# A change to a kernel

A Trainium2 kernel in raw Bass. Each change is traced through the code before it is run; then its result is given, and at the end why.

## The inputs

From the reference program:

~~~python
D_MODEL = 1024
BATCH = 1
SEQ = 256
DEPTH = 2
N_MEM = 256
D_MIX = D_MODEL
CONV_HEADS = 4
CONV_DIM = D_MIX // 4
CONV_WIDTH = 3
REC_HEADS = 4
REC_DIM = D_MIX // 2
REC_HEAD_DIM = REC_DIM // REC_HEADS
REC_EXPAND = 128
REC_FDIM = REC_HEADS * REC_EXPAND
CHUNK = 64
POOL_DIM = D_MIX - CONV_DIM - REC_DIM
POOL_WINDOWS = (2, 4, 8, 16)
POOL_GROUP = POOL_DIM // len(POOL_WINDOWS)
D_IN = 3 * CONV_DIM + 2 * REC_FDIM + 2 * REC_DIM + POOL_DIM
CA_HEADS = 4
CA_HEAD_DIM = D_MODEL // CA_HEADS
D_FF = 2816
ALPHA = (2.0 * DEPTH) ** 0.25
BETA = (8.0 * DEPTH) ** -0.25
LN_EPS = 1e-5
RMS_EPS = 1e-6
DEPTH_2 = 1
PLE_DIM = 256
LRU_WIDTH = D_MODEL
LRU_BLOCKS = 8
LRU_BLOCK = LRU_WIDTH // LRU_BLOCKS
CONV_WIDTH_2 = 4
LRU_C = 8.0
LRU_A_MIN = 0.9
LRU_A_MAX = 0.999
GLA_HEADS = 4
GLA_DK = D_MODEL // 2 // GLA_HEADS
GLA_DV = D_MODEL // GLA_HEADS
GLA_RANK = 16
GLA_TAU = 16.0
GLA_CHUNK = 64
N_EXPERTS = 32
TOP_K = 4
D_FF_2 = D_MODEL
SWIGLU_LIMIT = 7.0
SWIGLU_ALPHA = 1.702
def setup_inputs(seed=0):
    out = dict(first_inputs(seed))
    for name, value in second_inputs(seed + 1).items():
        if name != "x":
            out[name + "_2"] = value
    return out
def setup_inputs(seed=0):
    import zlib
    import numpy as np
    out = dict(_drawn_inputs(seed))
    spreads = {}
    factors = {'rec_norm_g': 4.74,
     'pool_scale': 3.691,
     'ln2_g_2': 8.66,
     'ln2_b_2': 8.146,
     'w_ple_gate_2': 23.656,
     'b_ple_gate_2': 200.0,
     'p_2': 5.97,
     'w_ple_2': 5.932}
    for name, (base, spread) in spreads.items():
        noise = np.random.default_rng([zlib.crc32(name.encode()), seed]).standard_normal(out[name].shape)
        drawn = base * np.exp(spread * noise) if base else spread * noise
        out[name] = __import__('jax').numpy.asarray(drawn.astype(out[name].dtype))
    for name, factor in factors.items():
        out[name] = (out[name] * factor).astype(out[name].dtype)
    return out
~~~

## The kernel

This version passes the check below. Parts that the changes do not touch are left out, as marked.

~~~python
from contextlib import ExitStack, contextmanager
import numpy as np
# ... lines 3 to 8 stand in the diff
AX = mybir.AxisListType
P = 128
T = 256
TT = T // P
D = 1024
DT = D // P
LAYERS = 2
FF = 2816
CH = 256
NCH = FF // CH
RING = 12
SLOT = 2048
ALPHA = (2.0 * LAYERS) ** 0.25
# ... lines 22 to 31 left out
COLS2 = [("rec_lb", 8), ("rec_norm_g", 8), ("conv_w", 12), ("pool_scale", 4), ("conv_w_2", 32),
         ("conv_b_2", 8), ("lru_b_r_2", 8), ("lru_b_i_2", 8), ("lru_lambda_2", 8),
         ("gla_b_gate_2", 4), ("gla_norm_g_2", 2)]
COLS3 = [("ln1_g_2", 8), ("ln1_b_2", 8), ("ln2_g_2", 8), ("ln2_b_2", 8)]
Q, K, PR, SU, FQ, FK, AA, AX_, V, Y = 0, 1024, 2048, 3072, 4096, 5120, 6144, 7168, 7680, 9728
MEMT, KT, VM, CC, UP = 11776, 13824, 15872, 17920, 18432
# ... lines 38 to 43 stand in the diff
        self.place, self.per = {}, {}
        self.old_place, self.old_per = None, None
        self.slots = {}
        self.iters = {}
    def turn(self):
        self.old_place, self.old_per = self.place, self.per
        self.place, self.per = {}, {}
class Line:
    def __init__(self, book, sem, key, unit=1):
        self.book, self.sem, self.key, self.unit = book, sem, key, unit
        self.n, self.loops = 0, []
    def add(self, name):
        self.n += 1
        assert (self.key, name) not in self.book.place, (self.key, name)
        self.book.place[self.key, name] = (self.n, tuple(self.loops))
        return self.sem
    def at(self, name, plus=0, **iters):
        if self.book.old_place is None:
            return 1
        n, loops = self.book.old_place[self.key, name]
        v = plus + n
        for loop in loops:
            per = self.book.old_per[self.key, loop]
            it = iters[loop] if loop in iters else self.book.iters[loop]
            if per and not (isinstance(it, int) and it == 0):
                v = v + it * per
        return v * self.unit
@contextmanager
def counted(book, eng, name, n, lines, also=None):
    start = [ln.n for ln in lines]
    for ln in lines:
        ln.loops.append(name)
    with eng.Fori(0, n) as it:
        book.iters[name] = it
        if also:
            book.iters[also] = it
        yield it
    del book.iters[name]
    for ln, s in zip(lines, start):
        ln.loops.pop()
        ln.book.per[ln.key, name] = ln.n - s
        ln.n = s + (ln.n - s) * n
class Fork:
    def __init__(self, book, eng, name, lines):
        self.book, self.eng, self.name, self.lines = book, eng, name, lines
        self.start = [ln.n for ln in lines]
        self.most = list(self.start)
    def end(self, branch, offset):
        for i, ln in enumerate(self.lines):
            self.book.place[ln.key, (self.name, branch)] = (ln.n, ())
            if self.book.old_place is not None:
                ends = [self.book.old_place[ln.key, (self.name, b)][0] for b in ("few", "many")]
# ... lines 96 to 102 left out
        for ln, n in zip(self.lines, self.most):
            ln.n = n
def program(nc, book, a):
    book.iters = {}
    with ExitStack() as ctx:
        def sb(name, shape, dt=F32):
# ... lines 109 to 119 stand in the diff
        cols = sb("cols", [P, 3, P])
        cnt = sb("cnt", [P, 2, 17])
        wpool = sb("wpool", [P, 2, P])
        lbt = sb("lbt", [P, 2, 8])
        sp8 = sb("sp8", [P, 2, 8])
        stat = sb("stat", [P, TT, 2, 6])
        mv = sb("mv", [P, TT, 2])
        rstd = sb("rstd", [P, TT])
        small = sb("small", [P, 64])
        most = sb("most", [P, 1], mybir.dt.int32)
        taps = sb("taps", [P, 6])
        epsc = sb("epsc", [P, 3])
        smax = sb("smax", [P, HEADS, TT])
        ssum = sb("ssum", [P, HEADS, TT])
        brout = sb("brout", [1, 32])
        ps = ctx.enter_context(nc.psum_tensor("ps", [P, 8, 512], F32))
        loaded = [line(f"loaded{s}", 16) for s in range(RING)]
        used = [line(f"used{s}") for s in range(RING)]
        emptied = [line(f"emptied{b}") for b in range(8)]
        pe_full = line("pe_full")
# ... lines 140 to 145 stand in the diff
        prm = line("param_loads", 16)
        out_done = line("out_done", 16)
        passed = ctx.enter_context(nc.semaphore("passed"))
        slot_of = book.slots
        def w(off, size, shape=None, **kw):
            v = work[:, off:off + size]
            return v.rearrange(shape, **kw) if shape else v
        qT = w(Q, 1024, "p (g t) -> p g t", g=4)
        kT_ = w(K, 1024, "p (g t) -> p g t", g=4)
        pr = w(PR, 1024, "p (g t) -> p g t", g=4)
        su = w(SU, 1024, "p (g t) -> p g t", g=4)
        fq = w(FQ, 1024)
        fk = w(FK, 1024)
        attn = w(AA, 1024, "p (t h s) -> p t h s", t=TT, h=HEADS)
        cross = w(AX_, 512, "p (h s) -> p h s", h=HEADS)
        yT = w(Y, 2048, "p (g t) -> p g t", g=8)
# ... lines 162 to 167 stand in the diff
                for nm, rows in group:
                    if nm == name:
                        if isinstance(i, int):
                            return cols[:, b, at + i:at + i + n]
                        return cols[:, b, bass.ds(i + at, n)]
                    at += rows
        def key(tag, what, c):
            return (tag, what, c)
        def obank(tag, j):
            return (2, 3)[j] if tag == "r" else (2, 3, 4, 5)[j]
        def slot_used(eng, name, plus=0, **iters):
            s = slot_of[name]
            eng.wait_ge(used[s].sem, used[s].at(name, plus + 1, **iters))
# ... lines 181 to 184 left out
        def _(sp):
            def once(dst, src):
                sp.dma_start(dst, src).then_inc(first.add(first.n), 16)
            once(ident[:], a["c_ident"])
            once(h[:], a["x"].rearrange("a (t p) n -> p (a t) n", p=P))
            once(w(KT, 2048, "p (t n) -> p t n", t=TT), a["mem"].rearrange("a (t p) n -> p (a t) n", p=P))
# ... lines 191 to 194 left out
            sp.wait_ge(first.sem, 16 * 6)
            def load(name, src, shape, part=P, **kw):
# ... lines 197 to 207 left out
                sp.wait_ge(used[s].sem, used[s].at(name))
                plain(sp)
                sp.dma_start(dst, src).then_inc(loaded[s].sem, 16)
# ... lines 211 to 216 left out
            def ln_params(name, g, b, i):
# ... lines 218 to 223 left out
                sp.wait_ge(used[s].sem, used[s].at(name))
                plain(sp)
                for half, x in enumerate((g, b)):
                    sp.dma_start(ring[:, s, half * D:half * D + D],
                                 x[bass.ds(i, 1) if not isinstance(i, int) else slice(i, i + 1), :]
                                 .to_broadcast([P, D])).then_inc(loaded[s].sem, 16)
# ... lines 230 to 335 left out
        def _(pe):
            for s in range(RING):
                pe.sem_inc(used[s].sem, 1)
            for b in range(8):
                pe.sem_inc(emptied[b].sem, 1)
            def open_bank(b, name):
                emptied[b].add(name)
                pe.wait_ge(emptied[b].sem, emptied[b].at(name))
            def arrived(name, plus=0):
                s = slot_of[name]
                pe.wait_ge(loaded[s].sem, loaded[s].at(name, plus))
                return s
            def by_columns(name, bank, x, content=None):
                open_bank(bank, content or name)
                s = arrived(name)
                for pt in range(2):
                    for k in range(DT):
                        mm = pe.matmul(ps[:, bank, pt * T:pt * T + T],
                                       ring[:, s, k * CH + pt * P:k * CH + pt * P + P], x[:, k, :],
                                       start=(k == 0), stop=(k == DT - 1))
                mm.then_inc(used[s].sem, 1)
            def by_rows(name, lhs, is_first, is_last, plus=0):
                s = arrived(name, plus)
                for kk in range(2):
                    for t in range(TT):
                        for half in range(2):
                            mm = pe.matmul(ps[:, 4 + 2 * t + half, :], lhs(kk, t),
# ... lines 363 to 376 stand in the diff
                                mm = pe.matmul(ps[:, 4 + 2 * t + half, :], lhs(kk, t),
                                               ring[:, slots[i], kk * D + half * 512:kk * D + half * 512 + 512],
                                               start=False, stop=(i == 1 and kk == 1))
                        if t == 1:
                            mm.then_inc(used[slots[i]].sem, 1)
                    if t == 0:
                        mm.then_inc(pe_full.add(("t0", tag)), 1)
            def open_acc(name):
                for b in range(4, 8):
                    open_bank(b, name)
            def transposes(tag, src, ready):
                for t in range(TT):
                    ready(t)
                    for j in range(4):
                        if t == 0:
                            open_bank(j, ("T", tag))
# ... lines 393 to 396 left out
                mm.then_inc(pe_full.add(("T", tag)), 1)
            def all_copied(tag):
                for j in range(4):
                    pe.wait_ge(emptied[j].sem, emptied[j].at(("T", tag), 1))
            def after_ln(tag):
                def ready(t):
                    pe.wait_ge(dve_done.sem, dve_done.at(("hn", tag, t)))
# ... lines 404 to 437 stand in the diff
                else:
                    kk, qq = fk, fq
                    pe.wait_ge(dve_done.sem, dve_done.at(("F", tag, lv)))
                if lv == 8:
                    open_bank(6, ("A", tag, lv, 0))
# ... lines 443 to 445 left out
                    mm.then_inc(pe_full.add(("A", tag, lv, 0)), 1)
                    return
                for t in range(TT):
                    b = (6 if lv % 2 == 0 else 2) + t
                    open_bank(b, ("A", tag, lv, t))
# ... lines 451 to 454 left out
                    mm.then_inc(pe_full.add(("A", tag, lv, t)), 1)
            def outputs(tag, units, vals):
                per = units // HEADS
                pe.wait_ge(dve_done.sem, dve_done.at(("attn", tag)))
                for j in range(units // 2):
# ... lines 460 to 470 left out
                    mm.then_inc(pe_full.add(("O", tag, j)), 1)
            pe.wait_ge(first.sem, 16 * 6)
# ... lines 473 to 475 left out
            pe.wait_ge(prm.sem, prm.at("rows"))
# ... lines 477 to 479 left out
            mm.then_inc(pe_full.add("params"), 1)
            with counted(book, pe, "L", LAYERS, emptied + [pe_full]) as L:
# ... lines 482 to 490 left out
                pe.wait_ge(dve_done.sem, dve_done.at(("k", "r")))
# ... lines 492 to 500 left out
                for j in range(2):
# ... lines 502 to 507 left out
                    mm.then_inc(used[s].sem, 1)
# ... lines 509 to 514 left out
                pe.wait_ge(prm.sem, prm.at(("wpool", 3)))
# ... lines 516 to 519 left out
                mm.then_inc(pe_full.add("pool"), 1)
# ... lines 521 to 528 left out
                for j in range(2):
                    open_bank(j, ("ms", "r", j))
                    pe.wait_ge(act_done.sem, act_done.at(("sq", "r", j)))
                    pe.matmul(ps[:, j, :], ones[:], work[:, PR + 512 * j:PR + 512 * j + 512], start=True, stop=True)\
                        .then_inc(pe_full.add(("ms", "r", j)), 1)
# ... lines 534 to 540 left out
                last_rows(1, [(f"wo{j}", lambda kk, t, k0=k0: yT[:, k0 + kk, t * P:t * P + P],
                               lambda j=j: pe.wait_ge(dve_done.sem, dve_done.at(("y", "r", j - 2))))
                              for j, k0 in ((2, 2), (3, 4))])
                after_ln(1)
                def scores(hd):
# ... lines 546 to 553 left out
                    mm.then_inc(pe_full.add(("sc", hd)), 1)
                def weighted(hd):
                    pe.wait_ge(dve_done.sem, dve_done.at(("p", hd)))
# ... lines 557 to 562 left out
                    mm.then_inc(pe_full.add(("pT", hd)), 1)
# ... lines 564 to 571 left out
                    mm.then_inc(pe_full.add(("co", hd)), 1)
# ... lines 573 to 606 left out
            mm.then_inc(used[s].sem, 1)
# ... lines 608 to 612 left out
            for j in range(2):
# ... lines 614 to 618 left out
                if j == 0:
                    mm.then_inc(pe_full.add(("zg", 0)), 1)
            mm.then_inc(used[s].sem, 1)
            pe.wait_ge(dve_done.sem, dve_done.at("xc"))
            for which in ("r", "i"):
                s = arrived("lru" + which)
                for j in range(4):
# ... lines 626 to 631 left out
                    if j < 3:
                        mm.then_inc(pe_full.add(("lru", which, j)), 1)
                mm.then_inc(used[s].sem, 1)
# ... lines 635 to 651 left out
            for j in range(2):
                open_bank(j, ("ms", "g", j))
                for hh in range(2):
                    pe.wait_ge(act_done.sem, act_done.at(("sq", "g", 2 * j + hh)))
# ... lines 656 to 659 left out
                mm.then_inc(pe_full.add(("ms", "g", j)), 1)
            open_acc("w2o")
            for j in range(2):
                pe.wait_ge(dve_done.sem, dve_done.at(("y", "g", j)))
                by_rows(f"w2o{j}", lambda kk, t: yT[:, 2 * j + kk, t * P:t * P + P], j == 0, False)
            last_rows("A", [(f"w2o{j}", lambda kk, t, j=j: yT[:, 2 * j + kk, t * P:t * P + P],
                             lambda j=j: pe.wait_ge(dve_done.sem, dve_done.at(("y", "g", j)))) for j in (2, 3)])
# ... lines 667 to 674 left out
            mm.then_inc(used[s].sem, 1)
# ... lines 676 to 679 left out
            mm.then_inc(used[s].sem, 1)
            open_bank(2, "gT")
            pe.wait_ge(dve_done.sem, dve_done.at("gates"))
            for t in range(TT):
                mm = pe.transpose(ps[0:32, 2, t * P:t * P + P], work[:, GATES + t * 32:GATES + t * 32 + 32], ident[:])
            mm.then_inc(pe_full.add("gT"), 1)
# ... lines 686 to 692 left out
            mm.then_inc(used[s].sem, 1)
# ... lines 694 to 701 left out
            mm.then_inc(pe_full.add("pos"), 1)
            def gather(name):
# ... lines 704 to 708 left out
                mm.then_inc(pe_full.add(name), 1)
            def combine(name):
# ... lines 711 to 716 left out
                mm.then_inc(pe_full.add(name), 1)
            def few():
# ... lines 719 to 721 left out
                with counted(book, pe, "few", EXPERTS, emptied + [pe_full], "e") as e:
                    def gate_up(x):
                        open_bank(x, ("gu", x))
                        if x == 0:
                            pe.wait_ge(emptied[2].sem, emptied[2].at("xg"))
                        for j in (2 * x, 2 * x + 1):
                            pair = [arrived(("moe", what, j)) for what in "gu"]
                            for k in range(DT):
                                for lo, s in zip((0, CAP), pair):
                                    mm = pe.matmul(ps[lo:lo + CAP, x, j % 2 * CH:j % 2 * CH + CH],
                                                   work[:, XG + k * CAP:XG + k * CAP + CAP],
                                                   ring[:, s, k * CH:k * CH + CH],
                                                   start=(k == 0), stop=(k == DT - 1))
                                    if k == DT - 1:
                                        mm.then_inc(used[s].sem, 1)
                    def turned(x):
# ... lines 738 to 742 left out
                        mm.then_inc(pe_full.add(("gut", x)), 1)
# ... lines 744 to 753 left out
                    mm.then_inc(pe_full.add("GT"), 1)
                    open_bank(3, "y")
                    for j in range(4):
                        if j % 2 == 0:
                            pe.wait_ge(dve_done.sem, dve_done.at(("few", j // 2)))
# ... lines 759 to 766 left out
                        mm.then_inc(used[s].sem, 1)
                pe.wait_ge(emptied[3].sem, emptied[3].at("y", 1, few=EXPERTS - 1))
                combine("last")
            def many():
                with counted(book, pe, "many", EXPERTS, emptied + [pe_full], "e") as e:
                    def gate_up(j):
                        by_columns(("moe", "g", j), 2 * (j % 2), hT, ("all", "g", j))
                        by_columns(("moe", "u", j), 2 * (j % 2) + 1, hT, ("all", "u", j))
                    def down(j):
                        pe.wait_ge(dve_done.sem, dve_done.at(("act", j)))
                        by_rows(("moe", "d", j), lambda kk, t: work[:, ACTT + (2 * j + kk) * T + t * P:ACTT + (2 * j + kk) * T + t * P + P],
                                j == 0, j == 3)
# ... lines 779 to 787 left out
            pe.wait_ge(dve_done.sem, dve_done.at("most"))
# ... lines 789 to 804 left out
            mm.then_inc(used[s].sem, 1)
# ... lines 806 to 813 left out
            mm.then_inc(used[s].sem, 1)
# ... lines 815 to 825 left out
            mm.then_inc(used[s].sem, 1)
        @block.scalar
        def _(act):
            def done(ins, name):
                ins.then_inc(act_done.add(name), 1)
            def mine(name):
                act.wait_ge(act_done.sem, act_done.at(name))
            def copy_out(name, bank, dst, full):
                full()
                nc.scalar.copy(dst, ps[:, bank, :]).then_inc(emptied[bank].sem, 1)
            def pe_group(name):
                act.wait_ge(pe_full.sem, pe_full.at(name))
            def row(name, b, at):
# ... lines 839 to 841 left out
                act.dma_start(work[at:at + v.shape[0], Y + b * P:Y + b * P + P], v)\
                    .then_inc(prm.add("rows" if name == "ln2_b_2" else ("row", name)), 16)
            for b, group in enumerate((COLS1, COLS2, COLS3)):
# ... lines 845 to 848 left out
            def evac_T(tag, gname=None, i=None, dst=None):
                pe_group(("T", tag))
                for k in range(4):
                    bank = ps[:, k // 2, (k % 2) * T:(k % 2) * T + T]
                    if gname is None:
                        ins = nc.scalar.copy(dst[:, k, :], bank)
                    else:
                        ins = nc.scalar.activation(dst[:, k, :], bank, ACT.Identity,
                                                   bias=col(gname[1], i + k), scale=col(gname[0], i + k))
                    if k % 2:
                        ins.then_inc(emptied[k // 2].sem, 1)
            def ln(tag, gname, i):
                for t in range(TT):
                    act.wait_ge(dve_done.sem, dve_done.at(("var", tag, t)))
                    done(nc.scalar.activation(rstd[:, t:t + 1], mv[:, t, 1:2], ACT.Sqrt, bias=epsc[:, 0:1]),
# ... lines 864 to 879 stand in the diff
                    done(nc.scalar.activation(work[:, PR + 512 * j:PR + 512 * j + 512], ps[:, obank(tag, j), :],
                                              ACT.Square), ("sq", tag, j))
            def roots(tag, n, eps):
                for j in range(2):
                    pe_group(("ms", tag, j))
                    nc.scalar.activation(work[:, Q + 512 * j:Q + 512 * j + 512], ps[:, j, :], ACT.Sqrt,
                                         bias=epsc[:, eps:eps + 1], scale=1.0 / n).then_inc(emptied[j].sem, 1)
            evac_T("x", dst=hT)
# ... lines 888 to 890 left out
            nc.scalar.copy(flat[:, 0:230], ps[:, 0, 0:230])
            nc.scalar.copy(flat[:, 256:288], ps[:, 0, 256:288]).then_inc(emptied[0].sem, 1)
            act.wait_ge(emptied[0].sem, emptied[0].at("params", 1))
            done(nc.scalar.activation(small[:, 0:8], col("lru_lambda_2", 0, 8), ACT.Abs), "abs")
            mine("abs")
            done(nc.scalar.activation(small[:, 8:16], small[:, 0:8], ACT.Exp, scale=-1.0), "lexp")
            mine("lexp")
# ... lines 898 to 904 stand in the diff
                                  a["pool_w"].rearrange("l g c d -> c (l g) d")[:, bass.ds(L * 4 + g, 1), :]
                                  .rearrange("c a d -> c (a d)")).then_inc(prm.add(("wpool", g)), 16)
                ffn("f1")
                ln(0, ("ln_g", "ln_b"), L * 32)
                for j in range(2):
                    slot_used(act, f"rf{j}")
                    nc.scalar.activation(work[:, FQ + 512 * j:FQ + 512 * j + 512], ps[:, j, :], ACT.Sigmoid)\
                        .then_inc(emptied[j].sem, 1)
                for j in range(2):
                    copy_out(None, 2 + j, work[:, Q + 512 * j:Q + 512 * j + 512], lambda: slot_used(act, f"rq{j}"))
                copy_out(None, 0, w(CC, 512), lambda: slot_used(act, "cc"))
                slot_used(act, "cb")
                act.wait_ge(emptied[1].sem, emptied[1].at("ch", 1))
                nc.scalar.copy(w(CC, 512), ps[:, 0, :]).then_inc(emptied[0].sem, 1)
                slot_used(act, "pu")
                nc.scalar.copy(w(PU, 544, "p (g t) -> p g t", g=2)[:, :, 16:272],
                               ps[:, 1, :].rearrange("p (g t) -> p g t", g=2)).then_inc(emptied[1].sem, 1)
                slot_used(act, "ri1")
                for t in range(TT):
                    nc.scalar.copy(work[:, V + 512 * t:V + 512 * t + 512], ps[:, 4 + t, :])\
                        .then_inc(emptied[4 + t].sem, 1)
                for j in range(4):
                    copy_out(None, j % 2, work[:, KT + 512 * j:KT + 512 * j + 512], lambda: slot_used(act, f"ck{j}"))
# ... lines 928 to 932 left out
                for b in range(4, 8):
                    t, half = (b - 4) // 2, b % 2
                    nc.scalar.copy(valm[:, t, half * 512:half * 512 + 512], ps[:, b, :]).then_inc(emptied[b].sem, 1)
# ... lines 936 to 944 left out
                def expo(hd):
                    b = hd % 2
                    act.wait_ge(dve_done.sem, dve_done.at(("nm", hd)))
# ... lines 948 to 982 left out
            nc.scalar.copy(work[0:16, FQ:FQ + T], ps[0:16, 0, 0:T]).then_inc(emptied[0].sem, 1)
# ... lines 984 to 1000 left out
            act.wait_ge(dve_done.sem, dve_done.at("logsig"))
# ... lines 1002 to 1024 left out
            act.wait_ge(dve_done.sem, dve_done.at("ratio"))
            done(nc.scalar.activation(w(TH, 2048), w(TH, 2048), ACT.Sqrt, scale=2.0), "mult")
            act.wait_ge(h_ready.sem, h_ready.at(("h", 3), L=LAYERS - 1))
# ... lines 1028 to 1032 left out
            for j in range(4):
# ... lines 1034 to 1036 left out
                if j == 0:
                    act.wait_ge(dve_done.sem, dve_done.at("scan"))
                nc.scalar.activation(work[:, TH + 512 * (j % 2):TH + 512 * (j % 2) + 512], ps[:, j % 2, :],
                                     ACT.Sigmoid).then_inc(emptied[j % 2].sem, 1)
            for nm, fn in (("ga", ACT.Gelu_apprx_tanh), ("ma", ACT.Sigmoid)):
                if nm == "ma":
                    squares("g", 8)
                for j in range(4):
                    slot_used(act, f"{nm}{j}")
                    if j >= 2:
                        act.wait_ge(dve_done.sem, dve_done.at((nm, j - 2)))
                    elif nm == "ma":
                        act.wait_ge(dve_done.sem, dve_done.at(("ga", 2 + j)))
# ... lines 1050 to 1053 left out
            act.wait_ge(dve_done.sem, dve_done.at("rmax"))
# ... lines 1055 to 1060 left out
            nc.scalar.copy(w(BUP, 512), ps[:, 1, :]).then_inc(emptied[1].sem, 1)
            pe_group("gT")
            nc.scalar.copy(work[0:32, GT:GT + T], ps[0:32, 2, 0:T]).then_inc(emptied[2].sem, 1)
            def few():
                copy_out(None, 2, w(XG, 512), lambda: pe_group("xg0"))
                with counted(book, act, "few", EXPERTS, [act_done], "e") as e:
# ... lines 1067 to 1069 left out
                    for x in range(2):
                        act.wait_ge(dve_done.sem, dve_done.at(("gh", x)))
# ... lines 1072 to 1074 left out
                    nc.scalar.copy(w(GGT, 256), ps[:, 2, 0:256]).then_inc(emptied[2].sem, 1)
# ... lines 1076 to 1083 left out
            act.wait_ge(dve_done.sem, dve_done.at("most"))
# ... lines 1085 to 1094 left out
            nc.scalar.copy(w(FQ, 512), ps[:, 0, :]).then_inc(emptied[0].sem, 1)
# ... lines 1096 to 1102 left out
            for t in range(TT):
                act.wait_ge(dve_done.sem, dve_done.at(("out", t)))
# ... lines 1105 to 1108 left out
        def _(dve):
            v = nc.vector
            links = [0]
            def done(ins, name):
                ins.then_inc(dve_done.add(name), 1)
            def link(ins):
                links[0] += 1
                name = ("link", links[0])
                ins.then_inc(dve_done.add(name), 1)
                dve.wait_ge(dve_done.sem, dve_done.at(name))
            def mine(name):
                dve.wait_ge(dve_done.sem, dve_done.at(name))
            def pe_group(name):
                dve.wait_ge(pe_full.sem, pe_full.at(name))
            def bank_empty(b, name, **iters):
                dve.wait_ge(emptied[b].sem, emptied[b].at(name, 1, **iters))
            def evac_T(tag, gname=None, i=None, dst=None):
                pe_group(("T", tag))
                for k in range(4, 8):
                    bank = ps[:, k // 2, (k % 2) * T:(k % 2) * T + T]
# ... lines 1129 to 1135 left out
            def ln(tag, gname, i, alpha, full, banked=True):
                dve.wait_ge(h_ready.sem, h_ready.at(("h", tag), -1))
                for t in range(TT):
# ... lines 1139 to 1142 left out
                    for half in range(2):
                        c = slice(half * 512, half * 512 + 512)
                        src = ps[:, 4 + 2 * t + half, :] if banked else \
                            work[:, MACC + t * D + half * 512:MACC + t * D + half * 512 + 512]
# ... lines 1147 to 1161 left out
                    done(v.bn_aggr(mv[:, t, :], stat[:, t, :, :].rearrange("p a b -> p (a b)")), ("var", tag, t))
                    dve.wait_ge(act_done.sem, act_done.at(("std", tag, t)))
                    link(v.reciprocal(rstd[:, t:t + 1], rstd[:, t:t + 1]))
                    done(v.tensor_scalar(hn[:, t, :], hn[:, t, :], mv[:, t, 0:1], rstd[:, t:t + 1],
                                         ALU.subtract, ALU.mult), ("hn", tag, t))
                evac_T(tag, gname, i, hT)
# ... lines 1168 to 1185 stand in the diff
                    x = w(off, 1024, "p (b a n) -> p b a n", a=2, n=n)
                    return x[:, :, 0, :], x[:, :, 1, :]
                nb = 1024 // (2 * n)
                (q0, q1), (k0, k1), (p0, p1), (s0, s1) = (halves(o) for o in (Q, K, PR, SU))
                fq1, fk0 = halves(FQ)[1], halves(FK)[0]
# ... lines 1191 to 1211 left out
            for ins in (v.memset(ones[:], 1.0), v.memset(epsc[:, 0:1], LN_EPS), v.memset(epsc[:, 1:2], 1e-6),
                        v.memset(epsc[:, 2:3], 1.0), v.memset(wpool[:], 0.0), v.memset(w(AA, 1024), 0.0),
                        v.memset(w(FQ, 2048), 0.0), v.memset(w(UP, 516), 0.0), v.memset(w(PU, 544), 0.0)):
                pass
            done(ins, "zeros")
            dve.wait_ge(first.sem, 16 * 6)
            v.tensor_copy(mask[:].rearrange("p l t -> p (l t)"), w(V, 1024))
            evac_T("x", dst=hT)
# ... lines 1220 to 1223 left out
            v.tensor_tensor(small[:, 24:28], la, small[:, 48:52], ALU.subtract)
            done(v.tensor_tensor(small[:, 28:32], lb_, small[:, 48:52], ALU.subtract), "consts0")
            dve.wait_ge(act_done.sem, act_done.at("lbexp"))
# ... lines 1227 to 1230 left out
            v.tensor_tensor(lbt[:, 0, 0:4], small[:, 32:36], small[:, 32:36], ALU.subtract)
            link(v.tensor_tensor(small[:, 56:60], small[:, 32:36], small[:, 36:40], ALU.add))
            link(v.tensor_tensor(lbt[:, 0, 4:8], small[:, 56:60], small[:, 32:36], ALU.subtract))
            v.tensor_scalar(lbt[:, 1, :], lbt[:, 0, :], -1.0, 1.0, ALU.mult, ALU.add)
            link(v.tensor_scalar(small[:, 40:48], col("lru_lambda_2", 0, 8), -1.0, 0.0, ALU.mult, ALU.max))
            link(v.tensor_tensor(small[:, 40:48], small[:, 40:48], small[:, 16:24], ALU.add))
# ... lines 1237 to 1243 stand in the diff
                    if hd % 2 == 0:
                        bank_empty(hd // 2, f"rf{hd // 2}")
                    ins = v.tensor_scalar(pr[:, hd, :], work[:, FQ + hd * T:FQ + hd * T + T],
                                          lbt[:, 1, bass.ds(L * 4 + hd, 1)], lbt[:, 0, bass.ds(L * 4 + hd, 1)],
                                          ALU.mult, ALU.add)
                link(ins)
                v.memset(w(SU, 1024), 1.0)
                done(v.tensor_scalar(w(K, 1024), w(PR, 1024), -1.0, 1.0, ALU.mult, ALU.add), ("k", "r"))
# ... lines 1252 to 1255 left out
                slot_used(dve, "ch")
# ... lines 1257 to 1293 left out
                def o_copy(hd):
                    pe_group(("co", hd))
                    v.tensor_copy(work[:, PR + 512 * hd:PR + 512 * hd + 512], ps[:, 3, :]).then_inc(emptied[3].sem, 1)
# ... lines 1297 to 1325 left out
            for hd in range(HEADS):
                dve.wait_ge(act_done.sem, act_done.at(("zabs", hd // 2 * 2 + 1)))
# ... lines 1328 to 1332 left out
            dve.wait_ge(act_done.sem, act_done.at("zln"))
            done(v.tensor_tensor(w(SU, 1024), w(SU, 1024), w(PR, 1024), ALU.subtract), "logsig")
            dve.wait_ge(act_done.sem, act_done.at("decay"))
            v.memset(w(SU, 1024), 1.0)
            dve.wait_ge(act_done.sem, act_done.at("tanh"))
# ... lines 1338 to 1340 left out
            dve.wait_ge(act_done.sem, act_done.at("mult"))
# ... lines 1342 to 1393 left out
            dve.wait_ge(loaded[s].sem, loaded[s].at("tri"))
# ... lines 1395 to 1405 left out
            v.memset(small[:, 60:61], 0.0).then_inc(used[s].sem, 1)
            dve.wait_ge(act_done.sem, act_done.at("rexp"))
# ... lines 1408 to 1415 left out
            dve.wait_ge(loaded[s].sem, loaded[s].at("before"))
            v.tensor_copy(w(IOTA, P), ring[:, s, P:2 * P])
            pe_group("pos")
            v.tensor_copy(w(POS, 64), ps[:, 0, 0:64]).then_inc(used[s].sem, 1)
# ... lines 1420 to 1437 left out
            def few():
# ... lines 1439 to 1441 left out
                with counted(book, dve, "few", EXPERTS, [dve_done, sel_ready], "e") as e:
                    dve.wait_ge(pe_full.sem, pe_full.at(("gut", 0), -1))
                    for t in range(TT):
                        pos, _, gate = of_expert(e, t)
                        v.tensor_scalar(w(GG + t * P, P), w(IOTA, P), pos, gate, ALU.is_equal, ALU.mult)
                    select(e + 1, "sel")
                    for x in range(2):
# ... lines 1449 to 1460 left out
                        dve.wait_ge(act_done.sem, act_done.at(("sig", x)))
# ... lines 1462 to 1464 left out
            def many():
                biases_out()
                with counted(book, dve, "many", EXPERTS, [dve_done], "e") as e:
                    def swish(j):
# ... lines 1469 to 1484 left out
                        dve.wait_ge(act_done.sem, act_done.at(("sg", j)))
# ... lines 1486 to 1520 left out
        def _(pool):
            g = nc.gpsimd
            def done(ins, name):
                ins.then_inc(pool_done.add(name), 1)
# ... lines 1525 to 1529 left out
            def residual(tag):
                name = ("lnp", tag)
                s = slot_of[name]
                pool.wait_ge(loaded[s].sem, loaded[s].at(name))
                for t in range(TT):
                    pool.wait_ge(dve_done.sem, dve_done.at(("hn", tag, t)))
# ... lines 1536 to 1540 left out
                pool.sem_inc(used[s].sem, 1)
            pool.wait_ge(first.sem, 16 * 6)
            pool.sem_inc(h_ready.add("x"), 1)
            pool.wait_ge(dve_done.sem, dve_done.at("zeros"))
            with counted(book, pool, "L", LAYERS, [pool_done, h_ready]) as L:
                residual(0)
                up = w(UP, 516, "p (g t) -> p g t", g=2)
# ... lines 1548 to 1581 left out
            pool.wait_ge(dve_done.sem, dve_done.at("xc"))
# ... lines 1583 to 1620 left out
    book = Book()
# ... lines 1622 to 1630 left out
~~~

## The check

Each version is built for the chip and then run in the instruction-level simulator with its race detector on. The run must end, and the outputs must be finite and agree with the reference within bounds. A version can fail by a data race, a semaphore race, a deadlock, NaN or inf, wrong values, a read of memory that it has not written, or a refusal by the build. The simulator fills memory that was never written with NaN and refuses most reads of bytes that still belong to an earlier tile.

## Change 1, to the kernel above

~~~diff
--- before.py
+++ after.py
@@ -3,6 +3,7 @@
 import concourse.bass as bass
 from concourse import mybir
 F32 = mybir.dt.float32
+F32R = mybir.dt.float32r
 U8 = mybir.dt.uint8
 ALU = mybir.AluOpType
 ACT = mybir.ActivationFunctionType
@@ -38,6 +39,7 @@
 PU, SA, SB, PM, TC = 8704, 18948, 19492, 20036, 20548
 XC, XA, R, IG, TH = 11776, 13824, 13824, 15904, 17952
 WORK = 20804
+GH_, UH_, DH_, HTH, HTL, HDH, HDL = KT, VM, Q, PR, Y, V, 18952
 NORM_OF = {"f1": 0, "f2": 3}
 class Book:
     def __init__(self):
@@ -109,11 +111,19 @@
             return ctx.enter_context(nc.sbuf_tensor(name, shape, dt))
         def line(name, unit=1):
             return Line(book, ctx.enter_context(nc.semaphore(name)), name, unit)
-        ring = sb("ring", [P, RING, SLOT])
+        with nc.sbuf_tensor("ring", [P, RING, SLOT], F32) as ring, nc.sbuf_tensor("work", [P, WORK], F32) as work:
+            pass
+        ring_halves = [sb(f"ring_halves{i}", [P, SLOT], F32R) for i in range(RING)]
+        work_halves, at = {}, 0
+        for off, size in sorted(((DH_, 2048), (HTH, 2048), (HDL, 1024), (HDH, 1024), (HTL, 2048), (GH_, 2048), (UH_, 2048))):
+            if off > at:
+                sb(f"between{off}", [P, off - at])
+            work_halves[off] = sb(f"work_halves{off}", [P, size], F32R)
+            at = off + size
+        sb("after_halves", [P, WORK - at])
         h = sb("h", [P, TT, D])
         hn = sb("hn", [P, TT, D])
         hT = sb("hT", [P, DT, T])
-        work = sb("work", [P, WORK])
         ident = sb("ident", [P, P])
         ones = sb("ones", [P, P])
         mask = sb("mask", [P, 8, P], U8)
@@ -140,6 +150,8 @@
         act_done = line("act_done")
         dve_done = line("dve_done")
         pool_done = line("pool_done")
+        hi_done = line("hi_done")
+        lo_done = line("lo_done")
         sel_ready = line("sel_ready")
         h_ready = line("h_ready")
         first = line("first_loads", 16)
@@ -162,6 +174,14 @@
         memT = w(MEMT, 2048, "p (g t) -> p g t", g=8)
         keyT = w(KT, 2048, "p (g t) -> p g t", g=8)
         valm = w(VM, 2048, "p (t n) -> p t n", t=TT)
+        def wr(off, size):
+            base = max(o for o in work_halves if o <= off)
+            return work_halves[base][:, off - base:off - base + size]
+        def chunk_event(line_, tag, what, c, i=None):
+            n = {"gate": 3 * c - 3, "up": 3 * c - 2, "down": 3 * c + 2}[what]
+            if (what, c) == ("down", 10):
+                n = 30
+            return line_.at((tag, "gate", 1), n if i is None else i * 12 + n)
         def col(name, i, n=1):
             for b, group in enumerate((COLS1, COLS2, COLS3)):
                 at = 0
@@ -363,14 +383,14 @@
                                            ring[:, s, kk * D + half * 512:kk * D + half * 512 + 512],
                                            start=(is_first and kk == 0), stop=(is_last and kk == 1))
                 mm.then_inc(used[s].sem, 1)
-            def last_rows(tag, pair, iters={}):
+            def last_rows(tag, pair):
                 slots = []
                 for t in range(TT):
                     for i, (name, lhs, ready) in enumerate(pair):
                         if t == 0:
                             ready()
                             s = slot_of[name]
-                            pe.wait_ge(loaded[s].sem, loaded[s].at(name, **iters))
+                            pe.wait_ge(loaded[s].sem, loaded[s].at(name))
                             slots.append(s)
                         for kk in range(2):
                             for half in range(2):
@@ -404,34 +424,61 @@
                 transposes(tag, hn, ready)
                 all_copied(tag)
             def ffn(tag):
-                def gate_up(c):
-                    by_columns(key(tag, "gate", c), 2 * (c % 2), hT)
-                    by_columns(key(tag, "up", c), 2 * (c % 2) + 1, hT)
+                xh, xl = (wr(at, 2048).rearrange("p (k t) -> p k t", k=DT) for at in (HTH, HTL))
+                def gate_up(c, i=None):
+                    for what, bank, at in (("gate", 2 * (c % 2), GH_), ("up", 2 * (c % 2) + 1, UH_)):
+                        name = key(tag, what, c)
+                        open_bank(bank, name)
+                        pe.wait_ge(lo_done.sem, chunk_event(lo_done, tag, what, c, i))
+                        s = slot_of[name]
+                        for pt in range(2):
+                            for k in range(DT):
+                                o = k * CH + pt * P
+                                high, low = wr(at + o, P), ring_halves[s][:, o:o + P]
+                                for n, (wt, x) in enumerate(((high, xh), (high, xl), (low, xh))):
+                                    mm = pe.matmul(ps[:, bank, pt * T:pt * T + T], wt, x[:, k, :],
+                                                   start=(k == 0 and n == 0), stop=(k == DT - 1 and n == 2))
+                        mm.then_inc(used[s].sem, 1)
+                def products(c, t, kk, s, at, is_first=False, is_last=False):
+                    o = kk * T + t * P
+                    high = wr(HDH + 512 * (c % 2) + o, P)
+                    low = wr(HDL + 512 * (c % 2) + o, P)
+                    for half in range(2):
+                        o = kk * D + half * 512
+                        wh, wlow = wr(at + o, 512), ring_halves[s][:, o:o + 512]
+                        for n, (x, wt) in enumerate(((high, wh), (low, wh), (high, wlow))):
+                            mm = pe.matmul(ps[:, 4 + 2 * t + half, :], x, wt,
+                                           start=(is_first and n == 0), stop=(is_last and n == 2))
+                    return mm
                 def down(c, i=None):
-                    b = 2 * (c % 2) + 1
-                    pe.wait_ge(emptied[b].sem, emptied[b].at(key(tag, "up", c), 1 if i is None else i * 2 + 1))
-                    hid = w(FK + 512 * (c % 2) + 0, 512)
-                    by_rows(key(tag, "down", c), lambda kk, t: hid[:, kk * T + t * P:kk * T + t * P + P],
-                            c == 0, c == NCH - 1, 0 if i is None else i)
-                gate_up(0)
+                    pe.wait_ge(lo_done.sem, chunk_event(lo_done, tag, "down", c, i))
+                    s = slot_of[key(tag, "down", c)]
+                    for kk in range(2):
+                        for t in range(TT):
+                            mm = products(c, t, kk, s, DH_, c == 0 and kk == 0)
+                    mm.then_inc(used[s].sem, 1)
+                by_columns(key(tag, "gate", 0), 0, hT)
+                by_columns(key(tag, "up", 0), 1, hT)
+                pe.wait_ge(dve_done.sem, dve_done.at(("low", tag)))
                 gate_up(1)
                 open_acc((tag, "acc"))
                 down(0)
                 with counted(book, pe, "c" + tag, 2, emptied + [pe_full]) as i:
-                    gate_up(2)
-                    down(1, i)
-                    for c in range(3, 6):
-                        gate_up(c)
-                        down(c - 1)
+                    for c in range(2, 6):
+                        gate_up(c, i)
+                        down(c - 1, i)
                 gate_up(10)
-                c9 = {"c" + tag: 1}
-                s9 = key(tag, "down", 5)
-                def hid(b):
-                    return lambda kk, t: work[:, FK + 512 * b + kk * T + t * P:FK + 512 * b + kk * T + t * P + P]
-                last_rows(NORM_OF[tag], [
-                    (s9, hid(1), lambda: pe.wait_ge(emptied[3].sem, emptied[3].at(key(tag, "up", 5), 1, **c9))),
-                    (key(tag, "down", 10), hid(0),
-                     lambda: pe.wait_ge(emptied[1].sem, emptied[1].at(key(tag, "up", 10), 1)))], c9)
+                for t in range(TT):
+                    for c, name, at in ((9, key(tag, "down", 5), DH_), (10, key(tag, "down", 10), UH_)):
+                        if t == 0:
+                            pe.wait_ge(lo_done.sem, chunk_event(lo_done, tag, "down", c))
+                        s = slot_of[name]
+                        for kk in range(2):
+                            mm = products(c, t, kk, s, at, is_last=(c == 10 and kk == 1))
+                        if t == 1:
+                            mm.then_inc(used[s].sem, 1)
+                    if t == 0:
+                        mm.then_inc(pe_full.add(("t0", NORM_OF[tag])), 1)
             def level(tag, lv):
                 if lv == 0:
                     kk, qq = w(K, 1024), w(Q, 1024)
@@ -864,16 +911,55 @@
                          ("std", tag, t))
                 evac_T(tag, gname, i, hT)
             def ffn(tag):
-                def gate(c):
+                def high(what, c, at, again="", plus=0, **iters):
+                    name = key(tag, what, c)
+                    s = slot_of[name]
+                    act.wait_ge(loaded[s].sem, loaded[s].at(name, plus, **iters))
+                    nc.scalar.copy(wr(at, SLOT), ring[:, s, :])\
+                        .then_inc(hi_done.add((tag, what, c) + ((again,) if again else ())), 1)
+                def silu(c):
                     slot_used(act, key(tag, "gate", c))
                     nc.scalar.activation(w(FQ + 512 * (c % 2), 512), ps[:, 2 * (c % 2), :], ACT.Silu)\
                         .then_inc(emptied[2 * (c % 2)].sem, 1)
-                gate(0)
-                gate(1)
-                with counted(book, act, "c" + tag, 2, [act_done]):
+                def hidden(c):
+                    b = 2 * (c % 2) + 1
+                    act.wait_ge(emptied[b].sem, emptied[b].at(key(tag, "up", c), 1))
+                    done(nc.scalar.copy(wr(HDH + 512 * (c % 2), 512), w(FK + 512 * (c % 2), 512)), ("hid", tag, c))
+                for b, (what, c) in enumerate((("gate", 0), ("up", 0), ("gate", 1), ("up", 1))):
+                    act.wait_ge(emptied[b].sem, emptied[b].at(key(tag, what, c)))
+                done(nc.scalar.copy(wr(HTH, 2048), hT[:].rearrange("p k t -> p (k t)")), ("high", tag))
+                high("gate", 1, GH_)
+                silu(0)
+                hidden(0)
+                high("up", 1, UH_)
+                high("down", 0, DH_)
+                silu(1)
+                high("gate", 2, GH_, "first", **{"c" + tag: 0})
+                hidden(1)
+                high("up", 2, UH_, "first", **{"c" + tag: 0})
+                with counted(book, act, "c" + tag, 2, [act_done, hi_done]) as i:
                     for c in range(2, 6):
-                        gate(c)
-                gate(10)
+                        if c < 4:
+                            slot_used(act, key(tag, "down", c - 2), i)
+                        else:
+                            slot_used(act, key(tag, "down", c - 2))
+                        high("down", c - 1, DH_, *(("loop", i) if c == 2 else ()))
+                        silu(c)
+                        if c < 5:
+                            high("gate", c + 1, GH_)
+                        else:
+                            high("gate", 2, GH_, "loop", 1)
+                        hidden(c)
+                        if c < 5:
+                            high("up", c + 1, UH_)
+                        else:
+                            high("up", 2, UH_, "loop", 1)
+                last = {"c" + tag: 1}
+                slot_used(act, key(tag, "down", 4), **last)
+                high("down", 5, DH_, "last", **last)
+                silu(10)
+                hidden(10)
+                high("down", 10, UH_)
             def squares(tag, units):
                 for j in range(units // 2):
                     pe_group(("O", tag, j))
@@ -898,7 +984,7 @@
             act.wait_ge(dve_done.sem, dve_done.at("consts0"))
             done(nc.scalar.activation(small[:, 16:24], small[:, 8:16], ACT.Ln, bias=epsc[:, 2:3]), "lln")
             done(nc.scalar.activation(small[:, 32:40], small[:, 24:32], ACT.Exp), "lbexp")
-            with counted(book, act, "L", LAYERS, [act_done, prm]) as L:
+            with counted(book, act, "L", LAYERS, [act_done, hi_done, prm]) as L:
                 for g in range(4):
                     lo = 64 * (g % 2)
                     act.dma_start(wpool[lo:lo + 64, g // 2, lo:lo + 64],
@@ -1168,18 +1254,40 @@
             def acc_name(tag):
                 return {0: ("f1", "acc"), 1: "wo", 2: "co", 3: ("f2", "acc"), "A": "w2o"}[tag]
             def ffn(tag):
+                def low(what, c, at, again=""):
+                    name = (tag, what, c) + ((again,) if again else ())
+                    s = slot_of[key(tag, what, c)]
+                    dve.wait_ge(hi_done.sem, hi_done.at(name))
+                    v.tensor_tensor(ring_halves[s][:], ring[:, s, :], wr(at, SLOT).bitcast(F32), ALU.subtract)\
+                        .then_inc(lo_done.add(name), 1)
                 def up(c):
                     b = 2 * (c % 2) + 1
                     slot_used(dve, key(tag, "up", c))
                     bank_empty(b - 1, key(tag, "gate", c))
-                    v.scalar_tensor_tensor(out=w(FK + 512 * (c % 2), 512), in0=w(FQ + 512 * (c % 2), 512), scalar=0.5,
+                    hid = w(FK + 512 * (c % 2), 512)
+                    v.scalar_tensor_tensor(out=hid, in0=w(FQ + 512 * (c % 2), 512), scalar=0.5,
                                            in1=ps[:, b, :], op0=ALU.mult, op1=ALU.mult).then_inc(emptied[b].sem, 1)
+                    dve.wait_ge(act_done.sem, act_done.at(("hid", tag, c)))
+                    v.tensor_tensor(wr(HDL + 512 * (c % 2), 512), hid, wr(HDH + 512 * (c % 2), 512).bitcast(F32), ALU.subtract)
+                dve.wait_ge(act_done.sem, act_done.at(("high", tag)))
+                done(v.tensor_tensor(wr(HTL, 2048), hT[:].rearrange("p k t -> p (k t)"),
+                                     wr(HTH, 2048).bitcast(F32), ALU.subtract), ("low", tag))
+                low("gate", 1, GH_)
                 up(0)
+                low("up", 1, UH_)
+                low("down", 0, DH_)
+                low("gate", 2, GH_, "first")
                 up(1)
-                with counted(book, dve, "c" + tag, 2, [dve_done]):
+                low("up", 2, UH_, "first")
+                with counted(book, dve, "c" + tag, 2, [dve_done, lo_done]):
                     for c in range(2, 6):
+                        low("down", c - 1, DH_, "loop" if c == 2 else "")
+                        low(*(("gate", c + 1, GH_) if c < 5 else ("gate", 2, GH_, "loop")))
                         up(c)
+                        low(*(("up", c + 1, UH_) if c < 5 else ("up", 2, UH_, "loop")))
+                low("down", 5, DH_, "last")
                 up(10)
+                low("down", 10, UH_)
             def decay_step(tag, lv):
                 n = 1 << (lv - 1)
                 def halves(off):
@@ -1237,7 +1345,7 @@
             v.tensor_scalar(sp8[:, 0, :], small[:, 40:48], 8.0, None, ALU.mult)
             done(v.tensor_scalar(sp8[:, 1, :], small[:, 40:48], -8.0, None, ALU.mult), "consts")
             mine("consts")
-            with counted(book, dve, "L", LAYERS, [dve_done]) as L:
+            with counted(book, dve, "L", LAYERS, [dve_done, lo_done]) as L:
                 ffn("f1")
                 ln(0, ("ln_g", "ln_b"), L * 32, ALPHA, lambda: slot_used(dve, key("f1", "down", 10)))
                 for hd in range(HEADS):
~~~

### Trace

1. Hunks in order.
- `F32R` is added.
- `GH_`=13824, `UH_`=15872, `DH_`=0, `HTH`=2048, `HTL`=9728, `HDH`=7680 and `HDL`=18952 are offsets in `work`.
- `ring` and `work` are allocated first and released. `ring_halves`, `work_halves` and filler tensors are allocated next.
- New semaphores: `hi_done`, `lo_done`.
- New helpers: `wr`, `chunk_event`.
- `last_rows` loses `iters`.
- PE `ffn`: three float32r matmuls per product into banks 0-3 and 4-7, waiting on `lo_done`.
- ACT `ffn`: copies high parts and increments `hi_done`.
- ACT loop `L` counts `hi_done`.
- DVE `ffn`: subtracts to form low parts and increments `lo_done`.
- DVE loop `L` counts `lo_done`.

2. Layout. The ranges in elements are 0-2048, 2048-4096, gap, 7680-8704, gap, 9728-11776, gap, 13824-15872, 15872-17920, a gap of 1032, 18952-19976 and a tail of 828. They end at 20804 = `WORK`, so space does not grow. `wr(HDH + 512 + o, P)` with o up to 384 ends at 1024, inside its tensor. On using a released handle, the Trainium skill does not say.

3. Is `chunk_event` right? The DVE increments `lo_done` in this order, as offsets from gate 1.
- Before the loop: gate1=0, up1=1, down0=2, gate2=3, up2=4.
- Trip 0: down1=5, gate3=6, up3=7, on to down4=14, gate "loop"=15, up "loop"=16.
- Trip 1 adds 12 and ends at 26, 27, 28.
- After the loop: "last"=29, down10=30.

The formula gives gate2 3, gate3 6, up3 7, down4 14, gate2 at i=1 15, down1 at i=1 17, gate10 27, up10 28, down9 29, and the special case 30. Every value matches.

4. ACT's load waits. Twelve slots at three per chunk give a period of four chunks.
- `high("down", 1, DH_, "loop", i)` takes chunk 1, then chunk 5, the same arithmetic as the removed `by_rows(..., i)`.
- `high("gate", 2, GH_, "loop", 1)` takes the next load on gate 2's slot: chunk 6, then chunk 10.
- `slot_used(act, down c-2, i)` names chunks 0 and 4 for c=2, chunks 1 and 5 for c=3.

The slot assignment stands in lines 197-207, 211-216, 218-223 and 230-335, left out. Each slot still gets one `used` increment from the PE. The `hi_done` names are unique and equal those that `low` builds.

5. Deadlock? The waits pair up as follows.
- ACT: high hT, gate1, `silu(0)`, `hidden(0)`. DVE: low hT, gate1, `up(0)`. `hidden(0)` needs `up(0)`'s first instruction, which needs `silu(0)`, already issued.
- In the loop the DVE's `low(gate c+1)` precedes `up(c)`, and ACT issues `high(gate c+1)` before `hidden(c)`.
- ACT's wait on down c-2 needs the PE past `gate_up(c-1)`, whose events were produced one c earlier.
- Tail: ACT runs down5, `silu(10)`, `hidden(10)`, down10. DVE runs low down5, `up(10)`, low down10.

No wait points forward in a cycle.

6. Can a high buffer be overwritten while the PE reads it?
- `GH_` for c+1 is written after `silu(c)`, which waits `slot_used(gate c)`. That increment sits on the last matmul of the group. The Trainium skill, "TensorE: Matmul & The Clock Gate", states that matmuls complete in program order.
- `UH_` for c+1, and for down 10, is written after `hidden(c)`. That waits on `emptied[b]` from `up(c)`, which waited `slot_used(up c)`.
- `DH_` is written after `slot_used(down c-2)`, and for chunk 9 after down 4 of trip 1, which is chunk 8.
- The DVE's read of each high buffer is the instruction carrying `lo_done`, which the PE awaited.

All three buffers are guarded.

7. Hidden halves.
- `HDH[c%2]` was last read by down c-2, awaited at the top of the same c. `hidden(10)` follows the chunk 8 wait.
- The `HDL` write follows `act_done ("hid", tag, c)` and inherits that order.
- The DVE's reread of `hid` goes through ACT's wait on `emptied[b]`, so that same-engine read-after-write has a semaphore.
- Rewriting `FK[c%2]` in `up(c)` waits through `silu(c)`, the PE's gate c and `lo_done` gate c, which the DVE issues after `up(c-2)`.

The `HDL` write carries no increment of its own. Is it visible to the PE? The PE waits on `lo_done` down c, the increment of a later DVE instruction: `low("down", 0)` follows `up(0)`, `low(down c-1)` follows `up(c-1)`, "last" follows trip 1's `up(5)`, and down10 follows `up(10)`. The Trainium skill, "PSUM — Partial Sum Buffer", gives the VectorE queue as strict FIFO, and that increment is attached to an engine instruction, not a nop. This link is implied rather than explicit.

8. `hT` reads. ACT waits for `emptied[0..3]` at the opening values of gate0, up0, gate1 and up1. Those values include the `evac_T` increments of both ACT (banks 0, 1) and DVE (banks 2, 3). The DVE then waits `("high", tag)`, and the PE waits `("low", tag)` before `gate_up(1)`. The next `evac_T` into `hT` follows PE transposes issued later still.

9. Earlier tenants.
- `Y` holds the parameter rows, transposed before bank 0's "params" content is emptied, which step 8's wait includes.
- `V` holds the mask source. The DVE copies it before `up(0)`, whose increment gates the first `HDH` write.
- `KT` holds `mem`; its transposes are in lines left out.
- The zeroed `PU` begins at 8704, `UP` ends at 18948 and `AA` spans 6144-7168, so none is covered.
- `HDL` overlaps `SA` and `SB`; the pool code using them is left out.

10. Ownership by name.
- Every `wr` range is written whole under its own name before it is read, the `.bitcast(F32)` reads included.
- `ring_halves[s]` is written whole before the PE reads it.
- `ring[:, s]` is read by ACT and the DVE only after a fresh load, and the reload waits on `used`.
- After `ffn`, the printed lines rewrite `Q`, `K`, `PR`, `SU`, `V`, `KT` and `valm` through `work`.

No printed read finds the other name's bytes.

11. Operands, accumulation and values. Both operands of each new matmul are float32r, written by ACT or the DVE, so no DMA has a float32r destination. Outputs are 256 or 512 columns in one bank. `start` for pt=1 comes after pt=0's group has ended. Banks 4-7 each start once, at c=0, kk=0, n=0, and stop at c=10, kk=1. The sum high·high + high·low + low·high drops only low·low. The `("t0", ...)` increment is kept.

12. Weighing. Counts match, no cycle was found, and each overwrite has a wait. The riskiest new access is the PE's read of `HDL`, closed by `pe.wait_ge(lo_done.sem, chunk_event(lo_done, tag, "down", c, i))`. What remains open is the treatment of released, overlapping tensors and the omitted pool code on `SA` and `SB`; no printed line shows a fault there. The forecast is a pass.

Verdict before the run: it passes the check (chance of passing: 62 in 100).

### Result

The version passed the check.

## Why change 1 passed

A near version read memory that it had not written, or went out of bounds:

~~~text
RuntimeError: Attempt to read data for sbuf tensor work (id: 7) accessed memory that's potentially conflicting with
  - work_halves2048 (line 111, 
~~~

From that version to this one:

~~~diff
--- before.py
+++ after.py
@@ -40,5 +40,5 @@
 XC, XA, R, IG, TH = 11776, 13824, 13824, 15904, 17952
 WORK = 20804
-GH_, UH_, DH_, HTH, HTL, HDH = KT, VM, Q, PR, Y, V
+GH_, UH_, DH_, HTH, HTL, HDH, HDL = KT, VM, Q, PR, Y, V, 18952
 NORM_OF = {"f1": 0, "f2": 3}
 class Book:
@@ -116,5 +116,5 @@
         ring_halves = [sb(f"ring_halves{i}", [P, SLOT], F32R) for i in range(RING)]
         work_halves, at = {}, 0
-        for off, size in sorted(((DH_, 2048), (HTH, 2048), (FK, 1024), (HDH, 1024), (HTL, 2048), (GH_, 2048), (UH_, 2048))):
+        for off, size in sorted(((DH_, 2048), (HTH, 2048), (HDL, 1024), (HDH, 1024), (HTL, 2048), (GH_, 2048), (UH_, 2048))):
             if off > at:
                 sb(f"between{off}", [P, off - at])
@@ -443,5 +443,5 @@
                     o = kk * T + t * P
                     high = wr(HDH + 512 * (c % 2) + o, P)
-                    low = wr(FK + 512 * (c % 2) + o, P)
+                    low = wr(HDL + 512 * (c % 2) + o, P)
                     for half in range(2):
                         o = kk * D + half * 512
@@ -1259,5 +1259,5 @@
                     s = slot_of[key(tag, what, c)]
                     dve.wait_ge(hi_done.sem, hi_done.at(name))
-                    v.tensor_tensor(ring_halves[s][:], ring[:, s, :], w(at, SLOT), ALU.subtract)\
+                    v.tensor_tensor(ring_halves[s][:], ring[:, s, :], wr(at, SLOT).bitcast(F32), ALU.subtract)\
                         .then_inc(lo_done.add(name), 1)
                 def up(c):
@@ -1269,8 +1269,8 @@
                                            in1=ps[:, b, :], op0=ALU.mult, op1=ALU.mult).then_inc(emptied[b].sem, 1)
                     dve.wait_ge(act_done.sem, act_done.at(("hid", tag, c)))
-                    v.tensor_tensor(wr(FK + 512 * (c % 2), 512), hid, w(HDH + 512 * (c % 2), 512), ALU.subtract)
+                    v.tensor_tensor(wr(HDL + 512 * (c % 2), 512), hid, wr(HDH + 512 * (c % 2), 512).bitcast(F32), ALU.subtract)
                 dve.wait_ge(act_done.sem, act_done.at(("high", tag)))
-                done(v.tensor_tensor(wr(HTL, 2048), hT[:].rearrange("p k t -> p (k t)"), w(HTH, 2048),
-                                     ALU.subtract), ("low", tag))
+                done(v.tensor_tensor(wr(HTL, 2048), hT[:].rearrange("p k t -> p (k t)"),
+                                     wr(HTH, 2048).bitcast(F32), ALU.subtract), ("low", tag))
                 low("gate", 1, GH_)
                 up(0)
~~~

The change places float32r tensors on the bytes of the released `work` and `ring`, so one range has two names. The rule, confirmed by the near version's message, is the simulator's: it refuses most reads under one name of bytes last written under another.

The weakest place is the DVE's read of a high part that ACT has just written through `wr`. In the near version the DVE read `w(HTH, 2048)`, the name `work`, after `nc.scalar.copy(wr(HTH, 2048), ...)` had written those bytes as `work_halves2048` (`HTH` = `PR` = 2048). The message names that pair of tensors. It prints no instruction, but this subtraction is the one: an unchanged read would have been refused in the passing version too, and this is the only differing read of the bytes 2048-4096.

The passing version reads `wr(HTH, 2048).bitcast(F32)`, under the writer's name, and does the same in `low` and for `HDH`. The near version's `w(at, SLOT)` and `w(HDH + ...)` would likely have been refused too (not run).

Moving the low hidden half from `FK` to `HDL` leaves `hid` under the name `work` only; whether the `FK` placement alone fails was not run.

The bytes and waits of the refused read are the same in both versions, so that refusal concerns ownership, not order. The pass settles nothing about the chip.

The trace in hindsight. Step 10 decided it: each `wr` range is written and read under one name, the `.bitcast(F32)` reads included. Step 12 ranked the PE's `HDL` read as riskiest, while the near version broke on ownership.

No numbered step's reasoning is false; step 1's summary omits that chunk 0's gate and up still run through `by_columns` on float32 operands, without `lo_done`.

The result settles, for the simulator only, the doubts on released overlapping tensors (step 2) and on `HDL` over `SA` and `SB` (step 9). Step 7's implied order passed the race detector; on the chip it was not run.

Step 4 rested on the left-out slot assignment, step 9 on the left-out `mem` transposes and pool code, and step 10's claim on later rewrites covered printed lines only. Step 11 never checked that float32r is a legal ACT or DVE output.

To carry over. When a change overlays a second tensor of another dtype on the same SBUF bytes, check for every read which name last wrote those bytes, and that the read uses that name, with a bitcast where the other dtype is needed.
